# A change to a kernel

A Trainium2 kernel in raw Bass. Each change is traced through the code before it is run; then its result is given, and at the end why.

## The inputs

From the reference program:

~~~python
D_MODEL = 1024
BATCH = 1
SEQ = 512
DEPTH = 1
CHUNK = 64
N_META = 16
PAD = CHUNK - N_META
A_KDIM = 128
A_HEADS = D_MODEL // A_KDIM
A_FDIM = A_HEADS * A_KDIM
A_WIDTH = D_MODEL // 2
A_VDIM = A_WIDTH // A_HEADS
POOL_WINDOWS = (2, 4, 8, 16)
B_GROUPS = 4
B_WIDTH = D_MODEL // 2
B_GDIM = B_WIDTH // B_GROUPS
N_BRANCH = 2
SPLITS = (A_FDIM, 2 * A_FDIM, 2 * A_FDIM + A_WIDTH, 2 * A_FDIM + 2 * A_WIDTH,
          2 * A_FDIM + 2 * A_WIDTH + B_WIDTH, 2 * A_FDIM + 2 * A_WIDTH + B_WIDTH + D_MODEL)
IN_COLS = 2 * A_FDIM + 2 * A_WIDTH + B_WIDTH + N_BRANCH * D_MODEL
D_FF = ((8 * D_MODEL // 3 + 127) // 128) * 128
CONV_W = 3
EPS = 1e-6
DEPTH_2 = 2
HEAD_DIM = 64
N_Q_HEADS = 12
N_KV_HEADS_A = 4
N_MEM_HEADS = 4
N_MEM = 256
MIX_WIDTH = (N_Q_HEADS + N_MEM_HEADS) * HEAD_DIM
W_IN_A = (N_Q_HEADS + 2 * N_KV_HEADS_A + N_MEM_HEADS) * HEAD_DIM
W_IN_B = (3 * N_Q_HEADS + N_MEM_HEADS) * HEAD_DIM
WINDOW = 128
BLOCK = 128
GRID_W = 64
NA_ROWS_MAX = 8
NA_COLS = 16
def setup_inputs(seed=0):
    out = dict(first_inputs(seed))
    for name, value in second_inputs(seed + 1).items():
        if name != "x":
            out[name + "_2"] = value
    return out
def setup_inputs(seed=0):
    import zlib
    import numpy as np
    out = dict(_drawn_inputs(seed))
    spreads = {}
    factors = {'b_f': 8.0,
     'head_norm_g': 2.733,
     'conv_b': 8.0,
     'norm_mix_2': 6.479,
     'norm_ffn_2': 2.726,
     'norm_mem_2': 8.0,
     'norm_final_2': 2.875,
     'sink_a_2': 4.831}
    for name, (base, spread) in spreads.items():
        noise = np.random.default_rng([zlib.crc32(name.encode()), seed]).standard_normal(out[name].shape)
        drawn = base * np.exp(spread * noise) if base else spread * noise
        out[name] = __import__('jax').numpy.asarray(drawn.astype(out[name].dtype))
    for name, factor in factors.items():
        out[name] = (out[name] * factor).astype(out[name].dtype)
    return out
~~~

## The kernel

This version passes the check below. Parts that the changes do not touch are left out, as marked.

~~~python
from contextlib import ExitStack
import concourse.bass as bass
from concourse import mybir
from concourse.alu_op_type import AluOpType as ALU
ACT = mybir.ActivationFunctionType
AX = mybir.AxisListType
F32 = mybir.dt.float32
F32R = mybir.dt.float32r
U8 = mybir.dt.uint8
P = 128
D = 1024
KD = D // P
SEQ = 512
META = 16
T1 = META + SEQ
HALF = T1 // 2
EPS = 1e-6
# ... lines 18 to 21 left out
CHUNKS = SEQ // P
# ... lines 23 to 32 left out
GRID_R, GRID_C = 8, 64
# ... lines 34 to 36 left out
UNIT = KD * P
def columns():
    at, n = {}, 0
    for name, width in (("lb0", 8), ("lb1", 8), ("norm1", 8), ("b_f", 8), ("head_g", 4), ("pool_scale", 4),
                        ("norm2", 8), ("conv_w", 3 * FT), ("conv_b", FT), ("final_g", 8), ("mix_g", 16),
                        ("ffn_g", 16), ("mem_g", 8), ("out_g", 8), ("sink", QH)):
        at[name] = n
# ... lines 44 to 47 left out
    at, n = {}, 0
    for name, width in (("ident", P), ("ones", P), ("pair_ones", P), ("restart", T1), ("first_counts", 64),
                        ("eps", 1), ("slopes", QH)):
        at[name] = n
# ... lines 52 to 55 left out
def build(nc, t):
    pc, cc = columns(), constant_columns()
    ctx = ExitStack()
    with ctx:
        def sem(name):
            return ctx.enter_context(nc.semaphore(name))
        fixed = [(nc.sbuf_usable_end - nc.sbuf_bytes_remaining + 31) // 32 * 32]
        def sb(at, name, shape, dt=F32):
            size = 1 if dt == U8 else 4
            for n in shape[1:]:
                size *= n
            x = nc.alloc_sbuf_tensor_at(name, shape, dt, offset=at[0])
            at[0] += (size + 31) // 32 * 32
            return x
        par = sb(fixed, "par", [P, pc["all"]])
# ... lines 71 to 76 stand in the diff
        H = sb(fixed, "H", [P, KD, T1])
        z_hi = sb(fixed, "z_hi", [P, KD, T1], F32R)
        z_lo = sb(fixed, "z_lo", [P, KD, T1], F32R)
        region = fixed[0]
        at = [region]
        x_rows = sb(at, "x_rows", [P, CHUNKS, D])
        meta_rows = sb(at, "meta_rows", [META, D])
        mask_rows = sb(at, "mask_rows", [P, LEVELS * P])
        at = [region]
# ... lines 86 to 92 left out
        at = [scratch]
        sq = [sb(at, f"sq{i}", [P, T1]) for i in range(2)]
        acc = sb(at, "acc", [P, T1])
        rstd = sb(at, "rstd", [P, T1])
        sig = sb(at, "sig", [P, T1])
# ... lines 98 to 100 left out
        at = [scratch + 5 * 4 * T1]
# ... lines 102 to 104 left out
        at = [region]
        mix_hi = sb(at, "mix_hi", [P, KD, T1], F32R)
        mix_lo = sb(at, "mix_lo", [P, KD, T1], F32R)
        at = [region]
# ... lines 109 to 120 left out
        at = [scratch + 5 * 4 * T1]
# ... lines 122 to 130 left out
        at = [region]
# ... lines 132 to 137 left out
        at = [fixed[0] - 2 * 4 * KD * T1]
        ls = [sb(at, f"ls{i}", [P, 4, 3 * P]) for i in range(3)]
        bias = [sb(at, f"bias{i}", [P, GRID_R * (48 + 32 + 32)]) for i in range(3)]
# ... lines 141 to 143 left out
        at = [region]
        out_rows = sb(at, "out_rows", [P, CHUNKS, D])
        at = [scratch]
# ... lines 147 to 160 left out
        ps = [ctx.enter_context(nc.psum_tensor(f"ps{i}", [P, 2, 512], F32)) for i in range(4)]
        def out528(i):
            return ps[i][:, :, 0:HALF]
        def two(x):
            return x.rearrange("p (b n) -> p b n", b=2)
        ident = con[:, cc["ident"]:cc["ident"] + P]
        ones = con[:, cc["ones"]:cc["ones"] + P]
        pair_ones = con[:, cc["pair_ones"]:cc["pair_ones"] + P]
        restart = con[:, cc["restart"]:cc["restart"] + T1]
        eps = con[:, cc["eps"]:cc["eps"] + 1]
        def vec(name, i=0):
            return par[:, bass.ds(pc[name] + i, 1)]
# ... lines 173 to 184 left out
        ps_free = [sem(f"ps_free{i}") for i in range(2)]
# ... lines 186 to 198 left out
        class Round:
# ... lines 200 to 203 left out
            def at(self, name, count):
                return self.sems[name], count + self.base[name]
        def rounds(prefix, *counts, start={}):
            sems = stage(prefix, *counts[0])
            base, out = {n: start.get(n, 0) for n in sems}, []
            for c in counts:
                out.append(Round(sems, dict(base)))
# ... lines 211 to 217 stand in the diff
            "norm", norm_counts, norm_counts, plain, *[norm_counts] * 4, plain)
        norm_a, norm_f = (norm_a0, norm_a1), (norm_f0, norm_f1)
        ffn_counts = {"conv": 6 * FH, "sig": 2 * FH, "si": 2 * FH, "hi": 2 * FH, "lo": 2 * FH}
# ... lines 221 to 230 left out
        att_loaded, out_turned, out_copied, out_sent = (sem("att_loaded"), sem("out_turned"), sem("out_copied"),
# ... lines 232 to 234 left out
        for half in "ab":
# ... lines 236 to 242 left out
        UNITS, WIDTHS = {}, []
        for name, count, width in STREAM:
            UNITS[name] = len(WIDTHS)
            WIDTHS += [width] * count
        FREED, so_far = {}, (0, 0)
        for name, a, b in ([("qf", 8, 8), ("v", 1, 0), ("ogpin", 4, 0), ("pool", 2, 2), ("gates", 8, 8), ("oa", 2, 2),
# ... lines 249 to 255 left out
            so_far = (so_far[0] + a, so_far[1] + b)
        POOLED = tuple(1 + x for x in FREED["gates"])
        def psv(tokens, i):
            return ps[i][:, :, 0:HALF] if tokens == T1 else ps[i][:, 0, 0:tokens]
        def shaped(tokens, x):
            return two(x[:, 0:T1]) if tokens == T1 else x[:, 0:tokens]
# ... lines 262 to 275 left out
        def head_steps(eng, step):
            for h in range(3):
                step(h, h, h, 0)
            with eng.Fori(0, QH // 3 - 1) as g:
                for r in range(3):
# ... lines 281 to 286 stand in the diff
            if this == after:
                with eng.Fori(0, count) as i:
                    body(i, this)
            else:
                with eng.Fori(0, count - 1) as i:
# ... lines 292 to 394 left out
        def _(pool):
# ... lines 396 to 401 left out
            def norm_odd(s, tokens, order=None):
                for k in range(1, KD, 2):
                    pool.wait_ge(*s.at("hi", k + 1))
                    lo, z, hi = z_lo[:, k, 0:tokens], sq[k % 2][:, 0:tokens], z_hi[:, k, 0:tokens].bitcast(F32)
                    if order:
                        lo, z, hi = blocked(lo), natural(z), blocked(hi)
# ... lines 408 to 477 left out
            for l in range(2):
# ... lines 479 to 482 left out
                pool.wait_ge(ps_free[1], FREED[f"v{l}"][1] + 1)
# ... lines 484 to 486 left out
                def prepare(h, g, r):
# ... lines 488 to 490 left out
                    if l == 1:
# ... lines 492 to 503 left out
                        x.then_inc(s["bias"], 1)
# ... lines 505 to 510 left out
        def _(act):
            def split_hi(n, s, width=UNIT):
                act.wait_ge(w_loaded[s], (n - s) * 8 + 16)
                act.wait_ge(used, n + 1)
                act.activation(w_hi[s][:, 0:width], raw[s][:, 0:width], ACT.Copy).then_inc(hi_done, 1)
# ... lines 516 to 518 left out
            for k in range(KD):
                act.wait_ge(x_turned, k + 1)
                act.activation(H[:, k, META:], ps[k % 2][:, 0, :], ACT.Copy).then_inc(x_copied, 1)
            act.wait_ge(meta_turned, 1)
            act.activation(H[:, :, 0:META], ps[2][:, 0, 0:KD * META].rearrange("p (k t) -> p k t", k=KD), ACT.Copy)\
               .then_inc(x_copied, 1)
            split_hi(0, 0)
            split_hi(1, 1)
            def squares(s, tokens, x):
                for k in range(KD):
# ... lines 529 to 542 stand in the diff
                    if order:
                        hi, z = blocked(hi), natural(z)
                    act.wait_ge(*s.at("z", k + 1))
# ... lines 546 to 552 stand in the diff
                split_hi(n + 2 * h + 2, 0)
                act.wait_ge(used, n + 2 * h + 3)
                act.activation(two(sig[:, :]), out528(0), ACT.Sigmoid).then_inc(qs["sig"], 1)
                split_hi(n + 2 * h + 3, 1)
# ... lines 557 to 566 left out
            act.activation(V[:, 0:2, :], ps[0][:, :, :], ACT.Copy).then_inc(ps_free[0], 1)
            act.activation(V0[:, :], ps[2][0:META, 0, :], ACT.Copy).then_inc(vs["act"], 1)
            split_hi(n + 5, 1)
            n = UNITS["ogpin"]
            def og_step(j):
                split_hi(n + 2 * j + 2, 0)
                act.wait_ge(used, n + 2 * j + 3)
                act.activation(two(sig[:, :]), out528(0), ACT.Sigmoid).then_inc(ops["sig"], 1)
                split_hi(n + 2 * j + 3, 1)
                act.wait_ge(used, n + 2 * j + 4)
                act.activation(two(pin[:, j, PADC:]), out528(1), ACT.Copy).then_inc(ops["pin"], 1)
            with act.Fori(0, 4) as j:
                og_step(j)
            for g in range(4):
                act.wait_ge(pools["sum"], g + 1)
# ... lines 582 to 585 left out
            def head(h):
                act.wait_ge(mx["scan"], h + 1)
                act.activation(lf[:, :], qf[:, 2 * h + 1, :], ACT.Ln, scale=lbc[:, 1, bass.ds(h, 1)],
                               bias=lbc[:, 0, bass.ds(h, 1)]).then_inc(mx["ln"], 1)
# ... lines 590 to 596 left out
                act.activation(qe[:, :], A[:, META:], ACT.Exp).then_inc(mx["qe_exp"], 1)
                act.activation(dec[:, 0:3], A[:, META + P - 1:META + 3 * P:P], ACT.Exp).then_inc(mx["qe_exp"], 1)
# ... lines 599 to 614 left out
            def pair(p):
# ... lines 616 to 618 left out
                act.activation(qf[:, 4 * p, META:], ps[3][:, 0, :], ACT.Copy).then_inc(mx["o_read"], 1)
                act.activation(qf[:, 4 * p, 0:META], ps[3][:, 1, 96:96 + META], ACT.Copy).then_inc(mx["o_read"], 1)
# ... lines 621 to 624 left out
            for g in range(4):
                act.activation(z_hi[:, 4 + g, :], pin[:, g, PADC:], ACT.Copy).then_inc(oas["hi"], 1)
            act.wait_ge(mx["o_read"], 9)
            for p in range(4):
                if p >= 2:
                    act.wait_ge(oas["sum"], p - 1)
                act.activation(sq[p % 2][:, :], qf[:, 4 * p, :], ACT.Square).then_inc(oas["sq"], 1)
            for p in range(4):
                act.wait_ge(oas["sum"], p + 1)
                if p >= 2:
                    act.wait_ge(oas["inv"], p - 1)
                act.activation(two((rstd, sig)[p % 2][:, :]), out528(p % 2), ACT.Sqrt, scale=1.0 / VD, bias=eps)\
                   .then_inc(ps_free[p % 2], 1)
            for p in range(4):
                act.wait_ge(oas["z"], p + 1)
                act.activation(z_hi[:, p, :], zt[p % 2][:, :], ACT.Copy).then_inc(oas["hi"], 1)
            n = UNITS["branch"]
            with act.Fori(0, 4) as i:
                for s in range(2):
                    m = 2 * i + s
                    act.activation(gates[:, m, :], gates[:, m, :], ACT.Sigmoid).then_inc(brs["sig"], 1)
                    act.activation(gates[:, HEADS + m, :], gates[:, HEADS + m, :], ACT.Sigmoid)\
                       .then_inc(brs["sig"], 1)
                    split_hi(n + m + 2, s)
                    act.wait_ge(brs["mixed"], m + 3)
                    act.activation(mix_hi[:, m, :], zt[s][:, :], ACT.Copy).then_inc(brs["hi"], 1)
            def residual_squares(name, tokens, sems):
                n, freed = UNITS[name], FREED[name]
                def body(i, width):
                    for s in range(2):
                        m = 2 * i + s
                        if width:
                            split_hi(n + m + 2, s, width)
                        if sems:
                            act.wait_ge(ps_free[s], freed[s] + 2 + i)
# ... lines 660 to 666 stand in the diff
                for c in range(2):
                    act.activation(mem_square[:, :], mem_rows[:, c, :], ACT.Square, accum_out=mem_stat[:, 0, c:c + 1])\
                       .then_inc(mem_step, 1)
                    act.wait_ge(mem_step, c + 1)
                act.activation(mem_stat[:, 1, :], mem_stat[:, 0, :], ACT.Sqrt, scale=1.0 / D, bias=eps)\
# ... lines 672 to 678 left out
            def ffn(tag, tokens, s, norm, between=None):
                for b, half in enumerate("ab"):
                    name = f"up{tag}_{half}"
                    n = UNITS[name]
                    def body(j, width):
# ... lines 684 to 686 left out
                        if tokens == T1:
                            act.activation(two(ub[:, 2:]), out528(0), ACT.Copy).then_inc(ps_free[0], 1)
                            act.wait_ge(*s.at("conv", 3 * jj + 3))
                            act.activation(sig[:, :], cv[2][:, :], ACT.Sigmoid).then_inc(s["sig"], 1)
                        else:
                            act.activation(sig[:, 0:tokens], psv(tokens, 0), ACT.Sigmoid).then_inc(s["sig"], 1)
                        split_hi(n + 2 * j + 3, 1, width)
                        act.wait_ge(ps_free[1], FREED[name][1] + 2 + j)
                        act.activation(g_hi[:, j, 0:tokens], gv[0][:, 0:tokens], ACT.Copy).then_inc(s["hi"], 1)
# ... lines 696 to 701 left out
            def memory_keys(l, t_):
                act.wait_ge(used, n + 4 * l + t_ + 3)
                for j in range(2):
                    x = act.activation(mk[:, MH * l + 2 * t_ + j, :], ps[t_][j * HD:(j + 1) * HD, 0, 0:NMEM], ACT.Copy)
                x.then_inc(ps_free[t_], 1)
            split_hi(n + 2, 0)
# ... lines 708 to 714 stand in the diff
                    act.wait_ge(*norm_a0.at("acc", k))
                act.activation(sq[k % 2][:, 0:SEQ], h_tile(SEQ, k), ACT.Square).then_inc(norm_a0["sq"], 1)
                if k == 3:
                    split_hi(n + 4, 0)
                    split_hi(n + 5, 1)
            memory_keys(1, 0)
            split_hi(n + 6, 0)
            memory_keys(1, 1)
            split_hi(n + 7, 1)
# ... lines 724 to 730 stand in the diff
                    for s in range(2):
                        m = 2 * (first + i) + s
                        split_hi(n + m + 2, s, width)
# ... lines 734 to 743 left out
                else:
                    project(0, 3, k_heads, 0, 1.0, UNIT)
                project(0, (4, 6)[l], q_heads, QH, HD ** -0.5, WIDTHS[UNITS[f"v{l}"]])
# ... lines 747 to 758 stand in the diff
                        lo, width = span(memory, b)
                        act.activation(ls[r][:, b, lo:lo + width], ls[r][:, b, lo:lo + width], ACT.Exp,
                                       bias=neg_max[r][:, b:b + 1], accum_out=row_sum[r][:, b:b + 1])\
                           .then_inc(s["exp"], 1)
                def copy(h, memory, b):
# ... lines 764 to 766 left out
                    act.activation(pts[0][:, 0:width], ps[3][:, 0, 0:width], ACT.Copy).then_inc(s["pa"], 1)
                def step(h, r, n_, g):
# ... lines 769 to 771 left out
                    if mid:
                        memory = n_ - 1 >= QH
                        act.wait_ge(*s.at("neg", h))
                        if l == 0 and not memory:
                            act.activation(sink_exp[(r + 2) % 3][:, :], neg_max[(r + 2) % 3][:, :], ACT.Exp,
                                           bias=vec("sink", h - 1))
# ... lines 778 to 781 left out
                        exps(h - 1, (r + 2) % 3, memory, (2, 3))
                head_steps(act, step)
                for k in range(KD):
# ... lines 785 to 796 stand in the diff
            act.wait_ge(out_turned, 2)
            for c in range(CHUNKS):
                act.activation(out_rows[:, c, D // 2:], ps[c][:, 1, :], ACT.Copy).then_inc(out_copied, 1)
        @block.vector
        def _(dve):
            def split_lo(n, s, width=UNIT):
                dve.wait_ge(hi_done, n + 1)
                dve.tensor_tensor(w_lo[s][:, 0:width], raw[s][:, 0:width], w_hi[s][:, 0:width].bitcast(F32),
                                  ALU.subtract).then_inc(lo_done, 1)
# ... lines 806 to 813 left out
            dve.tensor_tensor(lbc[:, 0, :], lbc[:, 2, :], lbc[:, 3, :], ALU.add).then_inc(lb_step, 1)
            dve.wait_ge(lb_step, 5)
            dve.reciprocal(lbc[:, 1, :], lbc[:, 0, :]).then_inc(lb_step, 1)
            dve.wait_ge(lb_step, 6)
            dve.tensor_tensor(lbc[:, 0, :], lbc[:, 2, :], lbc[:, 1, :], ALU.mult).then_inc(lb_step, 1)
            dve.wait_ge(lb_step, 7)
            dve.tensor_scalar(lbc[:, 1, :], lbc[:, 0, :], -1.0, 1.0, ALU.mult, ALU.add).then_inc(lb_step, 1)
            dve.tensor_scalar(lbc[:, 2, :], lbc[:, 0, :], 1.0, -1.0, ALU.mult, ALU.add).then_inc(lb_step, 1)
            dve.tensor_copy(masks[:, :, :].rearrange("p a b -> p (a b)"), mask_rows[:, :]).then_inc(masks_ready, 1)
            split_lo(0, 0)
            split_lo(1, 1)
            def sum_squares(s, tokens):
                dve.memset(acc[:, 0:tokens], 0.0).then_inc(s["acc"], 1)
                for k in range(KD):
                    dve.wait_ge(*s.at("sq", k + 1))
# ... lines 829 to 843 stand in the diff
                            lo, z, hi = blocked(lo), natural(z), blocked(hi)
                        dve.wait_ge(*s.at("hi", k))
                        dve.tensor_tensor(lo, z, hi, ALU.subtract).then_inc(s["even"], 1)
            sum_squares(n1, T1)
            norm_scale(n1, T1, lambda k: H[:, k, :], lambda k: vec("norm1", k))
            n = UNITS["qf"]
            with dve.Fori(0, HEADS) as h:
                split_lo(n + 2 * h + 2, 0)
                dve.wait_ge(qs["sig"], h + 1)
                dve.tensor_tensor(two(qf[:, 2 * h, :]), out528(0), two(sig[:, :]), ALU.mult).then_inc(ps_free[0], 1)
# ... lines 854 to 862 left out
            with dve.Fori(0, 4) as j:
                split_lo(n + 2 * j + 2, 0)
                dve.wait_ge(ops["sig"], j + 1)
                dve.tensor_tensor(two(og[:, j, :]), out528(0), two(sig[:, :]), ALU.mult).then_inc(ps_free[0], 1)
# ... lines 867 to 871 left out
            def head(h):
                dve.wait_ge(mx["turn"], 10 * h + 1)
                dve.tensor_scalar(kk[:, :], qf[:, 2 * h + 1, :], lbc[:, 2, bass.ds(h, 1)], lbc[:, 1, bass.ds(h, 1)],
                                  ALU.mult, ALU.add).then_inc(mx["k"], 1)
                dve.wait_ge(mx["ln"], h + 1)
                dve.tensor_tensor_scan(A[:, :], restart, lf[:, :], 0.0, ALU.mult, ALU.add).then_inc(mx["scan"], 1)
# ... lines 878 to 992 left out
            def residual(name, tokens, sems, order=None):
                n, freed = UNITS[name], FREED[name]
                if sems:
                    dve.memset(acc[:, 0:tokens], 0.0).then_inc(sems["acc"], 1)
                def body(i, width):
                    for s in range(2):
# ... lines 999 to 1002 left out
                        tile, add = h_tile(tokens, m), psv(tokens, s)
                        if tokens == T1:
                            tile = two(tile)
                        elif order:
                            tile, add = natural(tile), blocked(add)
                        dve.tensor_tensor(tile, tile, add, ALU.add).then_inc(ps_free[s], 1)
                        if sems:
                            dve.wait_ge(*sems.at("sq", m + 1))
                            dve.wait_ge(*sems.at("acc", m + 1))
                            dve.tensor_tensor(acc[:, 0:tokens], acc[:, 0:tokens], sq[s][:, 0:tokens], ALU.add)\
                               .then_inc(sems["acc"], 1)
# ... lines 1014 to 1017 left out
            def memory_rows():
# ... lines 1019 to 1024 left out
                for k in range(KD):
                    dve.wait_ge(mem_hi, k + 1)
                    dve.scalar_tensor_tensor(mz_lo[:, k, :], turned_memory(k), vec("mem_g", k),
                                             mz_hi[:, k, :].bitcast(F32), ALU.mult, ALU.subtract).then_inc(mem_lo, 1)
            def ffn(tag, tokens, s, norm, between=None):
                for b, half in enumerate("ab"):
                    name = f"up{tag}_{half}"
                    n = UNITS[name]
                    def body(j, width):
                        jj = b * FH + j
                        split_lo(n + 2 * j + 2, 0, width)
                        if tokens == T1:
                            w = [vec("conv_w", i * FT + jj) for i in range(3)]
                            dve.wait_ge(ps_free[0], FREED[name][0] + 2 + j)
# ... lines 1039 to 1041 left out
                            dve.scalar_tensor_tensor(cv[1][:, :], ub[:, 1:1 + T1], w[1], cv[0][:, :],
                                                     ALU.mult, ALU.add).then_inc(s["conv"], 1)
                            dve.wait_ge(*s.at("conv", 3 * jj + 2))
                            dve.scalar_tensor_tensor(cv[2][:, :], ub[:, 0:T1], w[0], cv[1][:, :],
                                                     ALU.mult, ALU.add).then_inc(s["conv"], 1)
                            dve.wait_ge(*s.at("conv", 3 * jj + 3))
                            dve.wait_ge(*s.at("sig", jj + 1))
                            dve.tensor_tensor(si[:, :], cv[2][:, :], sig[:, :], ALU.mult).then_inc(s["si"], 1)
                        else:
                            dve.wait_ge(*s.at("sig", jj + 1))
# ... lines 1052 to 1057 left out
                        else:
                            dve.wait_ge(ps_free[0], FREED[name][0] + 2 + j)
# ... lines 1060 to 1065 left out
                    residual(f"down{tag}_{half}", tokens, norm if b else None)
            ffn("", T1, f1, fin, memory_rows)
            n = UNITS["mem"]
            def memory_values(l):
                dve.wait_ge(used, n + 4 * l + 6)
# ... lines 1071 to 1087 stand in the diff
                if k == 4:
                    split_lo(n + 4, 0)
                    split_lo(n + 5, 1)
                    memory_values(0)
# ... lines 1092 to 1097 left out
            def layer(l):
                norm_scale(norm_a[l], SEQ, lambda k: h_tile(SEQ, k), lambda k: vec("mix_g", KD * l + k), l)
                n = UNITS[f"qk{l}"]
                def body(i, width):
                    split_lo(n + 2 * i + 2, 0, width)
                    split_lo(n + 2 * i + 3, 1, width)
                peeled(dve, (5, 7)[l], body, UNIT, WIDTHS[UNITS[f"v{l}"]])
# ... lines 1105 to 1116 stand in the diff
                def biased(h, r, memory, b):
                    lo, width = span(memory, b)
                    out, x = ls[r][:, b, lo:lo + width], banks(r + b)[:, 0:width]
# ... lines 1120 to 1126 left out
                    else:
                        at_ = (0, 2 * P, 2 * P, 5 * P)[b]
                        dve.tensor_tensor(out, x, bias[r][:, at_:at_ + width], ALU.add).then_inc(s["ls"], 1)
# ... lines 1130 to 1139 left out
                def step(h, r, n_, g):
# ... lines 1141 to 1143 left out
                    if front:
                        dve.wait_ge(*s.at("t", 4 * h - 8))
                        if l == 1 and not memory:
                            dve.wait_ge(*s.at("bias", h + 1))
                        biased(h, r, memory, 0)
                        biased(h, r, memory, 1)
                    if back:
                        dve.wait_ge(*s.at("exp", 4 * h - 4))
                        if l == 0 and not back_memory:
                            dve.tensor_tensor(row_sum[rb][:, :], row_sum[rb][:, :], sink_exp[rb][:, :], ALU.add)\
                               .then_inc(s["sum"], 1)
                            dve.wait_ge(*s.at("sum", h - 1))
                        dve.reciprocal(rsum[rb][:, :], row_sum[rb][:, :]).then_inc(s["inv"], 1)
                        copy(h - 2, back_memory, 1)
                    if n_ >= 3:
                        dve.wait_ge(*s.at("inv", h - 2))
                        dve.wait_ge(*s.at("y", 4 * h - 8))
                        dve.tensor_tensor(y_tok[:, :, bass.ds(h * HD - 3 * HD, HD)], chunked(y_bank(r), 4),
                                          rsum[r][:, :].rearrange("p (c o) -> p c o", o=1)
                                                       .to_broadcast([P, 4, HD]), ALU.mult).then_inc(s["out"], 1)
# ... lines 1164 to 1171 left out
                    if front:
                        largest(h, r, memory, 3)
                        dve.wait_ge(*s.at("max", 4 * h + 4))
                        if l == 0 and not memory:
                            dve.tensor_scalar(neg_max[r][:, :], row_max[r][:, :], vec("sink", h), -1.0,
                                              ALU.max, ALU.mult).then_inc(s["neg"], 1)
# ... lines 1178 to 1181 left out
                for k in range(KD):
                    dve.wait_ge(*s.at("hi", k + 1))
                    dve.tensor_tensor(z_lo[:, k, 0:SEQ], ps[k % 2][:, 0, :], z_hi[:, k, 0:SEQ].bitcast(F32),
                                      ALU.subtract).then_inc(ps_free[k % 2], 1)
                residual(f"out{l}", SEQ, norm_f[l], l)
                norm_scale(norm_f[l], SEQ, lambda k: h_tile(SEQ, k), lambda k: vec("ffn_g", KD * l + k))
# ... lines 1188 to 1198 stand in the diff
            uses = [0, 0]
            def products(s, k, w0, rhs_hi, rhs_lo, outs, first, last):
                for w, rhs, a, b in ((w_hi, rhs_hi, first, False), (w_hi, rhs_lo, False, False),
                                     (w_lo, rhs_hi, False, last)):
                    for out, lo, width in outs:
# ... lines 1204 to 1213 left out
            def gemm(name, tokens, count, hi, lo, kt=KD, tile_ready=None):
                n, freed = UNITS[name], FREED[name]
                def pair(i, tile_ready):
                    for s in range(2):
                        pe.wait_ge(ps_free[s], freed[s] + 1 + i)
                        pe.wait_ge(lo_done, n + 2 * i + s + 3)
                        outs = outs528(s) if tokens == T1 else [(ps[s][:, 0, 0:tokens], 0, tokens)]
# ... lines 1221 to 1232 left out
            def z_tile(s):
                return lambda k: pe.wait_ge(*s.at(("even", "odd")[k % 2], k // 2 + 1))
            pe.wait_ge(const_loaded, 64)
            pe.wait_ge(x_loaded, 80)
            for k in range(KD):
                if k >= 2:
                    pe.wait_ge(x_copied, k - 1)
                for c in range(CHUNKS):
                    x = pe.transpose(ps[k % 2][:, 0, c * P:(c + 1) * P], x_rows[:, c, k * P:(k + 1) * P], ident)
                x.then_inc(x_turned, 1)
            for k in range(KD):
# ... lines 1244 to 1257 stand in the diff
            pe.wait_ge(ps_free[0], uses[0] + 1)
            pe.wait_ge(ps_free[1], uses[1] + 1)
            into = [(ps[0], 0, META), (ps[0], 1, META + P), (ps[1], 0, META + 2 * P), (ps[1], 1, META + 3 * P),
# ... lines 1261 to 1282 left out
            for g in range(4):
# ... lines 1284 to 1289 left out
                x.then_inc(pools["sum"], 1)
# ... lines 1291 to 1373 left out
            for p in range(4):
                pe.wait_ge(oas["sq"], p + 1)
                pe.wait_ge(ps_free[p % 2], FREED["oa"][p % 2] + 1 + p // 2)
# ... lines 1377 to 1379 left out
                x.then_inc(oas["sum"], 1)
            n = UNITS["branch"]
            pe.wait_ge(oas["lo"], 8)
            pe.wait_ge(ps_free[0], FREED["out"][0] + 1)
            pe.wait_ge(ps_free[1], FREED["out"][1] + 1)
            with pe.Fori(0, 4) as i:
                for s in range(2):
# ... lines 1387 to 1389 left out
                    for k in range(KD):
                        x = products(s, k, 0, z_hi[:, k, :], z_lo[:, k, :], outs528(2 * s + k // 4),
                                     k % 4 == 0, k % 4 == 3)
# ... lines 1393 to 1408 stand in the diff
                    if b and between:
                        between()
                    gemm(f"down{tag}_{half}", tokens, 4, g_hi, g_lo, FH,
                         lambda k: pe.wait_ge(*s.at("lo", 2 + b * FH + k)))
            def memory_turned():
                pe.wait_ge(mem_step, 6)
                for k in range(KD):
                    for c in range(2):
# ... lines 1417 to 1423 stand in the diff
            for l in range(2):
                for s in range(2):
                    pe.wait_ge(ps_free[s], freed[s] + 1 + (2 * l, l)[s])
# ... lines 1427 to 1432 left out
                for s in range(2):
                    pe.wait_ge(lo_done, n + 4 * l + s + 5)
                    for kk_ in range(4):
                        k = 4 * s + kk_
                        for zz, ww, a, b in ((mz_hi, w_hi, k == 0, False), (mz_lo, w_hi, False, False),
                                             (mz_hi, w_lo, False, k == KD - 1)):
                            for c in range(2):
                                x = pe.matmul(ps[0][:, c, 0:NMEM], zz[:, k, c * P:(c + 1) * P],
# ... lines 1441 to 1449 stand in the diff
                for half in range((1, 2)[l]):
                    for i in range(count):
                        s, m = i % 2, n + count * half + i
                        if i == 0:
                            pe.wait_ge(ps_free[0], freed[0] + 1 + half)
                            pe.wait_ge(ps_free[1], freed[1] + 1 + half)
# ... lines 1456 to 1465 left out
                pe.wait_ge(ps_free[0], FREED[f"turn{l}"][0] + 1)
                pe.wait_ge(ps_free[1], FREED[f"turn{l}"][1] + 1)
# ... lines 1468 to 1518 left out
                for k in range(KD):
                    pe.wait_ge(ps_free[k % 2], FREED[f"turn{l}"][k % 2] + 1 + k // 2)
                    for c in range(4):
                        x = pe.transpose(ps[k % 2][:, 0, c * P:(c + 1) * P], y_tok[:, c, k * P:(k + 1) * P], ident)
# ... lines 1523 to 1534 stand in the diff
                    x = pe.transpose(ps[c][:, k // 4, k % 4 * P:(k % 4 + 1) * P],
                                     H[:, k, META + c * P:META + (c + 1) * P], ident)
                if k % 4 == 3:
                    x.then_inc(out_turned, 1)
def constants():
    import numpy as np
    cc = constant_columns()
    c = np.zeros((P, cc["all"]), np.float32)
    c[:, cc["ident"]:cc["ident"] + P] = np.eye(P)
    c[:, cc["ones"]:cc["ones"] + P] = 1
    c[:, cc["pair_ones"]:cc["pair_ones"] + P] = np.kron(np.eye(2), np.ones((VD, VD)))
    restart = np.ones(T1)
# ... lines 1547 to 1614 left out
~~~

## The check

Each version is built for the chip and then run in the instruction-level simulator with its race detector on. The run must end, and the outputs must be finite and agree with the reference within bounds. A version can fail by a data race, a semaphore race, a deadlock, NaN or inf, wrong values, a read of memory that it has not written, or a refusal by the build. The simulator fills memory that was never written with NaN and refuses most reads of bytes that still belong to an earlier tile.

## Change 1, to the kernel above

~~~diff
--- before.py
+++ after.py
@@ -71,6 +71,7 @@
         con = sb(fixed, "con", [P, cc["all"]])
         masks = sb(fixed, "masks", [P, LEVELS, P], U8)
         lbc = sb(fixed, "lbc", [P, 4, KD])
+        stat = sb(fixed, "stat", [P, 6, 6])
         raw = [sb(fixed, f"raw{i}", [P, SLOT]) for i in range(2)]
         w_hi = [sb(fixed, f"w_hi{i}", [P, SLOT], F32R) for i in range(2)]
         w_lo = [sb(fixed, f"w_lo{i}", [P, SLOT], F32R) for i in range(2)]
@@ -211,7 +212,7 @@
                 for n in sems:
                     base[n] += c[n]
             return out
-        norm_counts = {"sq": KD, "acc": KD + 1, "sum": 1, "root": 1, "inv": 1, "z": KD, "hi": KD, "even": KD // 2,
+        norm_counts = {"sq": KD, "acc": KD + 1, "sum": 1, "root": 1, "inv": 6, "wide": 1, "z": KD, "hi": KD, "even": KD // 2,
                        "odd": KD // 2}
         plain = {**norm_counts, "hi": 0, "even": 0, "odd": 0}
         n1, n2, fin, norm_a0, norm_f0, norm_a1, norm_f1, norm_o = rounds(
@@ -281,6 +282,8 @@
                     step(3 * g + (3 + r), r, 3, g + 1)
             for h in range(QH, AH + 3):
                 step(h, h % 3, h, h // 3)
+        def pieces(tokens):
+            return (6, T1 // 6) if tokens == T1 else (4, P)
         def h_tile(tokens, k):
             return H[:, k, :] if tokens == T1 else H[:, k, META:]
         def peeled(eng, count, body, this, after):
@@ -529,14 +532,10 @@
                     if k >= 2:
                         act.wait_ge(*s.at("acc", k))
                     act.activation(sq[k % 2][:, 0:tokens], x(k), ACT.Square).then_inc(s["sq"], 1)
-            def norm_act(s, tokens, buf):
-                act.wait_ge(*s.at("sum", 1))
-                if tokens == T1:
-                    act.activation(two(rstd[:, :]), out528(buf), ACT.Sqrt, scale=1.0 / D, bias=eps)\
-                       .then_inc(s["root"], 1)
-                else:
-                    act.activation(rstd[:, 0:tokens], ps[buf][:, 0, 0:tokens], ACT.Sqrt, scale=1.0 / D, bias=eps)\
-                       .then_inc(s["root"], 1)
+            def norm_act(s, tokens):
+                n, width = pieces(tokens)
+                act.wait_ge(*s.at("inv", 1))
+                act.activation(stat[0:width, 1, 0:n], stat[0:width, 0, 0:n], ACT.Sqrt).then_inc(s["root"], 1)
             def norm_hi(s, tokens, order=None):
                 for k in range(KD):
                     hi, z = z_hi[:, k, 0:tokens], sq[k % 2][:, 0:tokens]
@@ -546,7 +545,7 @@
                     act.activation(hi, z, ACT.Copy).then_inc(s["hi"], 1)
             act.wait_ge(x_copied, KD + 1)
             squares(n1, T1, lambda k: H[:, k, :])
-            norm_act(n1, T1, 0)
+            norm_act(n1, T1)
             norm_hi(n1, T1)
             n = UNITS["qf"]
             def qf_step(h):
@@ -660,7 +659,7 @@
                             act.activation(sq[s][:, 0:tokens], h_tile(tokens, m), ACT.Square).then_inc(sems["sq"], 1)
                 peeled(act, 4, body, WIDTHS[n], after(name, 8))
             residual_squares("out", T1, n2)
-            norm_act(n2, T1, 0)
+            norm_act(n2, T1)
             norm_hi(n2, T1)
             def memory_rows():
                 act.wait_ge(mem_loaded, 16)
@@ -708,7 +707,7 @@
             memory_keys(0, 0)
             split_hi(n + 3, 1)
             memory_keys(0, 1)
-            norm_act(fin, T1, 3)
+            norm_act(fin, T1)
             for k in range(KD):
                 act.wait_ge(*fin.at("z", k + 1))
                 if k >= 2:
@@ -724,7 +723,7 @@
             split_hi(n + 8, 0)
             split_hi(n + 9, 1)
             def layer(l):
-                norm_act(norm_a[l], SEQ, 0)
+                norm_act(norm_a[l], SEQ)
                 norm_hi(norm_a[l], SEQ, l)
                 n, freed = UNITS[f"qk{l}"], FREED[f"qk{l}"]
                 def project(i, first, into, at_, scale, width):
@@ -747,12 +746,14 @@
                 n = UNITS[f"v{l}"]
                 for half in range((1, 2)[l]):
                     count, width = ((2, KVA * HD), (4, 384))[l]
-                    for i in range(count):
+                    for i in range(count - 1):
                         m = count * half + i
                         split_hi(n + m + 2, i % 2, WIDTHS[n + m + 2])
                     act.wait_ge(used, n + count * (half + 1) + 2)
                     act.activation(v_tok[:, 0:2, half * width:(half + 1) * width], ps[0][:, :, 0:width], ACT.Copy)\
                        .then_inc(ps_free[0], 1)
+                    m = count * (half + 1) - 1
+                    split_hi(n + m + 2, 1, WIDTHS[n + m + 2])
                 s = atts[l]
                 def exps(h, r, memory, blocks):
                     for b in blocks:
@@ -785,12 +786,12 @@
                     act.wait_ge(*s.at("turned", k + 1))
                     act.activation(z_hi[:, k, 0:SEQ], ps[k % 2][:, 0, :], ACT.Copy).then_inc(s["hi"], 1)
                 residual_squares(f"out{l}", SEQ, norm_f[l])
-                norm_act(norm_f[l], SEQ, 0)
+                norm_act(norm_f[l], SEQ)
                 norm_hi(norm_f[l], SEQ)
                 ffn(str(l), SEQ, ffn2[l], (norm_a1, norm_o)[l])
             layer(0)
             layer(1)
-            norm_act(norm_o, SEQ, 0)
+            norm_act(norm_o, SEQ)
             act.wait_ge(out_turned, 1)
             for c in range(CHUNKS):
                 act.activation(out_rows[:, c, 0:D // 2], ps[c][:, 0, :], ACT.Copy)
@@ -829,15 +830,29 @@
                     dve.wait_ge(*s.at("acc", k + 1))
                     dve.tensor_tensor(acc[:, 0:tokens], acc[:, 0:tokens], sq[k % 2][:, 0:tokens], ALU.add)\
                        .then_inc(s["acc"], 1)
+            def norm_inverse(s, tokens):
+                n, width = pieces(tokens)
+                v, root, y, yy, f, better = (stat[0:width, i, 0:n] for i in range(6))
+                dve.wait_ge(*s.at("sum", 1))
+                dve.tensor_scalar(v, ps[2][0:width, 0, 0:n], 1.0 / D, EPS, ALU.mult, ALU.add).then_inc(s["inv"], 1)
+                dve.wait_ge(*s.at("root", 1))
+                dve.reciprocal(y, root).then_inc(s["inv"], 1)
+                dve.wait_ge(*s.at("inv", 2))
+                dve.tensor_tensor(yy, y, y, ALU.mult).then_inc(s["inv"], 1)
+                dve.wait_ge(*s.at("inv", 3))
+                dve.tensor_tensor(f, yy, v, ALU.mult).then_inc(s["inv"], 1)
+                dve.wait_ge(*s.at("inv", 4))
+                dve.tensor_scalar(f, f, -0.5, 1.5, ALU.mult, ALU.add).then_inc(s["inv"], 1)
+                dve.wait_ge(*s.at("inv", 5))
+                dve.tensor_tensor(better, y, f, ALU.mult).then_inc(s["inv"], 1)
+                dve.wait_ge(*s.at("wide", 1))
             def norm_scale(s, tokens, x, g, order=None):
-                dve.wait_ge(*s.at("root", 1))
-                dve.reciprocal(acc[:, 0:tokens], rstd[:, 0:tokens]).then_inc(s["inv"], 1)
-                dve.wait_ge(*s.at("inv", 1))
+                norm_inverse(s, tokens)
                 for k in range(KD):
                     if k >= 2:
                         dve.wait_ge(*s.at(("even", "odd")[k % 2], k // 2))
-                    dve.scalar_tensor_tensor(sq[k % 2][:, 0:tokens], x(k), g(k), acc[:, 0:tokens],
-                                             ALU.mult, ALU.mult).then_inc(s["z"], 1)
+                    dve.scalar_tensor_tensor(shaped(tokens, sq[k % 2]), two(x(k)) if tokens == T1 else x(k), g(k),
+                                             psv(tokens, 3), ALU.mult, ALU.mult).then_inc(s["z"], 1)
                     if k % 2:
                         lo, z, hi = z_lo[:, k - 1, 0:tokens], sq[0][:, 0:tokens], z_hi[:, k - 1, 0:tokens].bitcast(F32)
                         if order:
@@ -1071,17 +1086,15 @@
                 dve.tensor_copy(mv[:, 2 * l:2 * l + 2, :], ps[0][:, :, 0:NMEM]).then_inc(ps_free[0], 1)
             split_lo(n + 2, 0)
             split_lo(n + 3, 1)
-            dve.wait_ge(*fin.at("root", 1))
-            dve.reciprocal(sig[:, :], rstd[:, :]).then_inc(fin["inv"], 1)
+            norm_inverse(fin, T1)
             dve.memset(acc[:, 0:SEQ], 0.0).then_inc(norm_a0["acc"], 1)
-            dve.wait_ge(*fin.at("inv", 1))
             def add_square(k):
                 dve.wait_ge(*norm_a0.at("sq", k + 1))
                 dve.wait_ge(*norm_a0.at("acc", k + 1))
                 dve.tensor_tensor(acc[:, 0:SEQ], acc[:, 0:SEQ], sq[k % 2][:, 0:SEQ], ALU.add)\
                    .then_inc(norm_a0["acc"], 1)
             for k in range(KD):
-                dve.scalar_tensor_tensor(h_tile(SEQ, k), h_tile(SEQ, k), vec("final_g", k), sig[:, META:],
+                dve.scalar_tensor_tensor(two(H[:, k, :]), two(H[:, k, :]), vec("final_g", k), out528(3),
                                          ALU.mult, ALU.mult).then_inc(fin["z"], 1)
                 if k >= 1:
                     add_square(k - 1)
@@ -1105,12 +1118,14 @@
                 n = UNITS[f"v{l}"]
                 for half in range((1, 2)[l]):
                     count, width = ((2, KVA * HD), (4, 384))[l]
-                    for i in range(count):
+                    for i in range(count - 1):
                         m = count * half + i
                         split_lo(n + m + 2, i % 2, WIDTHS[n + m + 2])
                     dve.wait_ge(used, n + count * (half + 1) + 2)
                     dve.tensor_copy(v_tok[:, 2:4, half * width:(half + 1) * width], ps[1][:, :, 0:width])\
                        .then_inc(ps_free[1], 1)
+                    m = count * (half + 1) - 1
+                    split_lo(n + m + 2, 1, WIDTHS[n + m + 2])
                 s = atts[l]
                 if l == 0:
                     dve.wait_ge(att_loaded, 16)
@@ -1188,11 +1203,9 @@
                 ffn(str(l), SEQ, ffn2[l], (norm_a1, norm_o)[l])
             layer(0)
             layer(1)
-            dve.wait_ge(*norm_o.at("root", 1))
-            dve.reciprocal(acc[:, 0:SEQ], rstd[:, 0:SEQ]).then_inc(norm_o["inv"], 1)
-            dve.wait_ge(*norm_o.at("inv", 1))
+            norm_inverse(norm_o, SEQ)
             for k in range(KD):
-                dve.scalar_tensor_tensor(h_tile(SEQ, k), h_tile(SEQ, k), vec("out_g", k), acc[:, 0:SEQ],
+                dve.scalar_tensor_tensor(h_tile(SEQ, k), h_tile(SEQ, k), vec("out_g", k), psv(SEQ, 3),
                                          ALU.mult, ALU.mult).then_inc(norm_o["z"], 1)
         @block.tensor
         def _(pe):
@@ -1244,14 +1257,24 @@
                 x = pe.transpose(ps[2][:, 0, k * META:(k + 1) * META], meta_rows[:, k * P:(k + 1) * P],
                                  ident[0:META, 0:META])
             x.then_inc(meta_turned, 1)
-            def norm_sum(s, tokens, buf):
+            def norm_sum(s, tokens):
+                n, width = pieces(tokens)
                 pe.wait_ge(*s.at("acc", KD + 1))
-                for b in range(2):
-                    x = pe.matmul(ps[buf][:, b, 0:HALF], ones, acc[:, b * HALF:(b + 1) * HALF], start=True, stop=True)
+                for c in range(n):
+                    x = pe.matmul(ps[2][0:width, 0, c:c + 1], acc[:, c * width:(c + 1) * width], ones[:, 0:1],
+                                  start=True, stop=True)
                 x.then_inc(s["sum"], 1)
+            def norm_spread(s, tokens):
+                n, width = pieces(tokens)
+                pe.wait_ge(*s.at("inv", 6))
+                for c in range(n):
+                    b, lo = divmod(c * width, HALF) if tokens == T1 else (0, c * width)
+                    x = pe.matmul(ps[3][:, b, lo:lo + width], stat[0:width, 5, c:c + 1].to_broadcast([width, P]),
+                                  ident[0:width, 0:width], start=True, stop=True)
+                x.then_inc(s["wide"], 1)
             pe.wait_ge(x_copied, KD + 1)
-            norm_sum(n1, T1, 0)
-            pe.wait_ge(*n1.at("root", 1))
+            norm_sum(n1, T1)
+            norm_spread(n1, T1)
             gemm("qf", T1, HEADS, z_hi, z_lo, KD, z_tile(n1))
             uses = [HEADS, HEADS]
             n = UNITS["v"]
@@ -1393,16 +1416,6 @@
                     x.then_inc(used, 1)
             pe.wait_ge(brs["lo"], 10)
             gemm("out", T1, 4, mix_hi, mix_lo)
-            def norm_after(s, free, tokens):
-                pe.wait_ge(*s.at("acc", KD + 1))
-                pe.wait_ge(ps_free[0], free + 1)
-                if tokens == T1:
-                    outs = [(ps[0][:, b, 0:HALF], acc[:, b * HALF:(b + 1) * HALF]) for b in range(2)]
-                else:
-                    outs = [(ps[0][:, 0, 0:tokens], acc[:, 0:tokens])]
-                for out, x in outs:
-                    x = pe.matmul(out, ones, x, start=True, stop=True)
-                x.then_inc(s["sum"], 1)
             def ffn(tag, tokens, s, norm, between=None):
                 for b, half in enumerate("ab"):
                     gemm(f"up{tag}_{half}", tokens, FH, z_hi, z_lo, KD, None if b else z_tile(norm))
@@ -1417,7 +1430,8 @@
                         x = pe.transpose(turned_memory(k)[:, c * P:(c + 1) * P], mem_rows[:, c, k * P:(k + 1) * P],
                                          ident)
                 x.then_inc(mem_turned, 1)
-            norm_after(n2, FREED["up_a"][0], T1)
+            norm_sum(n2, T1)
+            norm_spread(n2, T1)
             ffn("", T1, f1, n2, memory_turned)
             n, freed = UNITS["mem"], FREED["mem"]
             pe.wait_ge(mem_lo, KD)
@@ -1441,9 +1455,11 @@
                                               ww[s][:, kk_ * NMEM:(kk_ + 1) * NMEM], start=a, stop=b)
                     x.then_inc(used, 1)
                 if l == 0:
-                    norm_sum(fin, T1, 3)
+                    norm_sum(fin, T1)
+                    norm_spread(fin, T1)
             def layer(l):
-                norm_after(norm_a[l], FREED[f"qk{l}"][0], SEQ)
+                norm_sum(norm_a[l], SEQ)
+                norm_spread(norm_a[l], SEQ)
                 gemm(f"qk{l}", SEQ, (5, 7)[l], z_hi, z_lo, KD, z_tile(norm_a[l]))
                 n, freed = UNITS[f"v{l}"], FREED[f"v{l}"]
                 count, kt, width = ((2, 4, KVA * HD), (4, 2, 384))[l]
@@ -1523,12 +1539,15 @@
                     x.then_inc(s["turned"], 1)
                 pe.wait_ge(ps_free[1], FREED[f"out{l}"][1] + 1)
                 gemm(f"out{l}", SEQ, 4, z_hi, z_lo)
-                norm_after(norm_f[l], FREED[f"up{l}_a"][0], SEQ)
+                norm_sum(norm_f[l], SEQ)
+                norm_spread(norm_f[l], SEQ)
                 ffn(str(l), SEQ, ffn2[l], norm_f[l])
             layer(0)
             layer(1)
+            pe.wait_ge(ps_free[0], so_far[0] + 1)
             pe.wait_ge(ps_free[1], so_far[1] + 1)
-            norm_after(norm_o, so_far[0], SEQ)
+            norm_sum(norm_o, SEQ)
+            norm_spread(norm_o, SEQ)
             for k in range(KD):
                 pe.wait_ge(*norm_o.at("z", k + 1))
                 for c in range(CHUNKS):
~~~

### Trace

1. Hunks in order.
 - `stat` [128,6,6] fp32 added to `fixed`, 144 bytes padded to 160.
 - `inv` becomes 6 per round, and a new semaphore `wide` counts 1.
 - `pieces` gives (6, 88) for 528 tokens and (4, 128) for 512.
 - ACT `norm_act` takes the root of `stat` slot 0 into slot 1.
 - ACT and DVE: the last weight split of each v half moves after the PSUM copy.
 - DVE `norm_inverse` reads `ps[2]` and refines 1/root in `stat`.
 - `norm_scale`, `fin` and `norm_o` now multiply by `ps[3]` instead of an SBUF tile.
 - PE `norm_sum` writes columns of `ps[2]`; `norm_spread` writes `ps[3]`; `norm_after` is removed, with its `ps_free[0]` wait.
 - For `norm_o`, PE waits on both `ps_free` values, then runs sum and spread, then the unchanged final transposes.

2. Shapes of the sum. `acc[:, c*88:(c+1)*88]` is the stationary operand [128,88] and `ones[:,0:1]` the moving one, so the output is [88,1] in `ps[2][0:88,0,c:c+1]`. Six columns cover 6*88 = 528. Each matmul has `start=True` in the same bank. The Trainium skill's PSUM page says such a start clears written-bits and not data, and nothing here accumulates across matmuls, so all six columns survive.

3. Shapes of the spread. Stationary `stat[0:88,5,c]` broadcast to [88,128] against a [88,88] identity gives [128,88] with out[m,n] = inverse[n]. `divmod(c*88, 264)` for c = 0, 2, 3, 5 gives (0,0), (0,176), (1,0), (1,176), so no output crosses a bank. For 512 tokens, c = 3 writes columns 384 to 511 of bank 0. These match `psv(tokens, 3)`. The DVE products have one PSUM input each and SBUF outputs.

4. Are the `stat` counts right? DVE raises `inv` at v (1), y (2), yy (3), f (4), f scaled (5), better (6). Its waits are root 1, inv 2, 3, 4, 5, then wide 1. ACT waits for `inv` 1 and PE for `inv` 6. Slot 5 is not rewritten before PE has read it, because DVE waits for `wide`. Slot 1 is rewritten by ACT only after the next round's first `inv`, which follows the old reciprocal. The base advances by 6 through `base[n] += c[n]`. The arithmetic y*(1.5 - 0.5*v*y*y) is one refinement of 1/sqrt(v), with v including `EPS`. No gap appears.

5. Moved v splits. For l = 0, ACT splits n+2, waits `used` at n+4, copies, then calls `split_hi(n + 3, 1, ...)`, whose own wait is also `used` at n+4. For l = 1, half 0, the wait is n+6 and the split is n+5, again needing n+6. DVE keeps the same unit order. No cycle is made.

6. Does `fin` deadlock, now that PE blocks in `norm_spread`? It needs DVE's `inv` 6, which needs ACT's root. ACT reaches `norm_act(fin, T1)` after `memory_keys(0, 1)`, which waits on `used` n+4. PE has raised that in the l = 0 key and value work before `norm_sum(fin, T1)`. DVE needs only splits n+2 and n+3 first. The chain ends. The `fin` product now scales the meta columns as well, but later reads start at META.

7. Removed waits: `norm_after`'s `ps_free[0]` guarded a write to `ps[0]`, which no longer occurs. `gemm` still waits `ps_free[s], freed[s] + 1 + i`. For n1, `pe.wait_ge(x_copied, KD + 1)` covers the old contents of `ps[2]` and of `ps[0]`.

8. Who writes `ps[3]` while DVE still reads it in `norm_scale`? For n1, n2, norm_a and norm_f the next PE work is a `gemm` into `ps[0]` and `ps[1]`, with `z_tile` waits up to k = 7. The last lo increments follow the last z products, so later PE work is ordered after the reads. For `fin`, l = 1 memory work uses the printed `ps[0]` and `ps[1]`, and the next spread waits for norm_a0's `inv` 6, which DVE raises after its loop.

9. The same question for `norm_o`. DVE runs `scalar_tensor_tensor(h_tile(SEQ, k), h_tile(SEQ, k), vec("out_g", k), psv(SEQ, 3), ...)` for k = 0 to 7, each time reading `ps[3][:,0,0:512]`. PE runs `pe.wait_ge(*norm_o.at("z", k + 1))` and then transposes into `ps[c][:, k // 4, k % 4 * P:(k % 4 + 1) * P]` for c in 0 to 3.

10. First trip, k = 0: z reaches 1 after DVE's first product. PE writes `ps[0]`, `ps[1]` and `ps[2]`, then `ps[3][:, 0, 0:128]` at c = 3. DVE continues at once to k = 1 with no wait inside the loop and reads `ps[3][:, 0, 0:512]`, whose first 128 columns are that target. Nothing orders the two.

11. Middle trip, k = 3: PE writes `ps[3][:, 0, 384:512]` after z = 4, while DVE's products k = 4 to 7 still read those columns. From k = 4 PE moves to bank 1, which DVE does not read here. The last trip, k = 7, is therefore harmless.

12. Does another line order them? The `ps_free` waits precede the sum and concern earlier uses. DVE's only PE wait is `wide` 1, before its loop. The old code read its inverse from SBUF `acc`, so the per-k handover was safe then; it is not now. TensorE writing and VectorE reading one bank × quadrant at once is also what the Trainium skill's PSUM page calls a bank collision. Columns overwritten by transposed output would additionally corrupt the scale of later k.

13. Weighing: norm rounds before the last are ordered, and no deadlock or illegal shape was found. The final norm overlaps PE transposes into `ps[3]` bank 0 with DVE reads of the inverse kept there. This conflict is unordered on every schedule; wrong values would be its consequence. The forecast is a data race at the final norm.

Verdict before the run: it fails with a data race (chance of passing: 4 in 100).

### Result

The version failed with a data race.

~~~text
PsumBankConflict: PSUM bank conflict (core 0): PE WRITE(ps3) and the earlier DVE READ(ps3) both use PSUM bank 6, partitions 0-31, and nothing orders them: the earlier instruction is DVE instruction #1646 and engine PE is only synchronized with DVE instructions through #1639.
Prior Instruction I-6284 : DVE TensorScalarPtr out=[dt.float32@H_60_set+3712:[[4224, 128], [1, 512]]] in=[dt.float32@H_60_set+3712:[[4224, 128], [1, 512]], dt.float32@par_49_set+191:[[204, 128], [1, 1]], dt.float32@ps3_set:[[1024, 128], [1, 512]]] op0=AluOpType.mult reverse0=False op1=AluOpType.mult reverse1=False apply_transpose=False is_tensor_scalar_addr=False is_scalar_tensor_tensor=True is_tensor_tensor_scan=False negate_second_output=False  update:S[norm_z]++1
Current Instruction I-12035 :  PE Matmult out=[dt.float32@ps3_set:[[1024, 128], [1, 128]]] in=[dt.float32@con_50_set:[[989, 128], [1, 128]], dt.float32@H_60_set+400:[[4224, 128], [1, 128]]] start_tensor_calc=True stop_tensor_calc=True is_transpose=True tile_size=(128, 128) tile_position=(0, 0) 
~~~

## Trying a fix

Step 10 found it. The PE write is k = 0, c = 3 (`H` + 400) into `ps3`, bank 6. DVE #1646 is the k = 7 product (`H` + 3712), seven past #1639, where `z` 1 leaves PE. PE must wait for all eight products.

~~~diff
--- before.py
+++ after.py
@@ -1549,6 +1549,6 @@
             norm_sum(norm_o, SEQ)
             norm_spread(norm_o, SEQ)
+            pe.wait_ge(*norm_o.at("z", KD))
             for k in range(KD):
-                pe.wait_ge(*norm_o.at("z", k + 1))
                 for c in range(CHUNKS):
                     x = pe.transpose(ps[c][:, k // 4, k % 4 * P:(k % 4 + 1) * P],
~~~

DVE raises `z` once per product, so count `KD` orders every read of `ps[3]` and every rewrite of `H` before the first transpose. The DVE loop waits for nothing from PE after `wide`, so no cycle arises, and ACT's reads of bank 0 still follow `out_turned`. No count or space changes. Earlier norms ran before this fault appeared; what remains is a fault in the last copies or the values, which seems unlikely. Chance of passing: 93 in 100.

The patched version passed the check.

The pass confirms that the PE wait for `norm_o`'s eighth `z` count, placed before the loop, removes the race; the patched version was not run on a chip. The patch cures the fault. It gives up the overlap of the final transposes with the out-scale products, including those into `ps[0]` to `ps[2]`, which needed only their own product. Deferring only the `ps[3]` bank 0 transposes until the eighth `z` count would keep that overlap for the others.

## Why change 1 failed

A wait for one tile's product covers the reads of that product and of the earlier ones only, while a factor shared by all eight tiles stays in use until the last one. Before the change the per-k wait was enough, because the shared inverse lay in SBUF `acc`, which no transpose writes.

That the check refuses such a pair when nothing orders it comes from the message. The Trainium skill's PSUM page says such accesses, when they overlap in time, raise an error and mostly return wrong data to the reader, so a run on the chip could go wrong too (not run).

The trace in hindsight. Steps 9 and 10 decided it, and the run bore them out.

Step 12 is false in "DVE's only PE wait is `wide` 1": `norm_inverse` also has `dve.wait_ge(*s.at("sum", 1))`, raised by PE. Both precede the loop, so the finding stands. Step 4's "Its waits are root 1, inv 2, 3, 4, 5, then wide 1" omits that same wait.

Step 7 lists only `norm_after`'s `ps_free[0]` among the removed waits. `pe.wait_ge(*n1.at("root", 1))` also went.

Steps 6 to 8 rest partly on left-out lines. The patched version's pass supports them in the simulator.

To carry over. When a factor that every tile's product reads moves from SBUF into a PSUM bank, list every later writer of that bank and check that each is ordered after the last read of the factor, since a wait for one tile's product leaves the later products' reads open.
